# A change to a kernel

A Trainium2 kernel in Tile for eight cores. Each change is traced through the code before it is run; then its result is given, and at the end why.

## The inputs

From the reference program:

~~~python
D_MODEL = 2048
BATCH = 1
SEQ = 512
DEPTH = 1
POOL_WINDOWS = (2, 4, 8, 16)
POOL_GROUPS = 4
POOL_GROUP_DIM = D_MODEL // 16
POOL_WIDTH = POOL_GROUPS * POOL_GROUP_DIM
GDN_HEAD_DIM = 128
GDN_HEADS = (3 * D_MODEL // 8) // GDN_HEAD_DIM
GDN_WIDTH = GDN_HEADS * GDN_HEAD_DIM
GDN_CONV = 4
GDN_CHUNK = 64
LRU_BLOCK_DIM = 128
LRU_WIDTH = D_MODEL - POOL_WIDTH - GDN_WIDTH
LRU_BLOCKS = LRU_WIDTH // LRU_BLOCK_DIM
LRU_CONV = 4
LRU_C = 8.0
IN_SIZES = (POOL_WIDTH, GDN_WIDTH, GDN_WIDTH, GDN_WIDTH, GDN_WIDTH, GDN_HEADS, GDN_HEADS, LRU_WIDTH, LRU_WIDTH)
IN_COLS = POOL_WIDTH + 4 * GDN_WIDTH + 2 * GDN_HEADS + 2 * LRU_WIDTH
D_FF = 3 * D_MODEL
FFN_CONV = 3
EPS = 1e-6
kernel_name = 'hymba_pool_gdn_rglru_convffn'
~~~

The reference program's inputs, by name, type and shape, before any split over the cores:

~~~text
x: bfloat16 [1, 512, 2048]
norm1_w: bfloat16 [1, 2048]
w_in: bfloat16 [1, 2048, 5132]
pool_w: bfloat16 [1, 4, 128, 128]
pool_b: bfloat16 [1, 4, 128]
pool_scale: bfloat16 [1, 512]
gdn_conv_w: bfloat16 [1, 4, 2304]
gdn_a_log: bfloat16 [1, 6]
gdn_dt_bias: bfloat16 [1, 6]
gdn_norm_w: bfloat16 [1, 128]
lru_conv_w: bfloat16 [1, 4, 768]
lru_conv_b: bfloat16 [1, 768]
lru_wa: bfloat16 [1, 6, 128, 128]
lru_ba: bfloat16 [1, 768]
lru_wx: bfloat16 [1, 6, 128, 128]
lru_bx: bfloat16 [1, 768]
lru_lambda: bfloat16 [1, 768]
w_out: bfloat16 [1, 2048, 2048]
norm2_w: bfloat16 [1, 2048]
ffn_up: bfloat16 [1, 2048, 12288]
ffn_conv_w: bfloat16 [1, 3, 6144]
ffn_down: bfloat16 [1, 6144, 2048]
final_norm_w: bfloat16 [2048]
~~~

## The kernel

This version passes the check below. Parts that the changes do not touch are left out, as marked.

~~~python
import numpy as np
import ml_dtypes
from concourse import mybir
import concourse.bass as bass
from concourse.mybir import AluOpType as A, ActivationFunctionType as F
BF = mybir.dt.bfloat16
F32 = mybir.dt.float32
GROUPS = [list(range(8))]
ALL8 = ("core_a", "core_b", "hbm")
LEVELS = (1, 2, 4, 8, 16, 32, 64)
EPS = 1e-6
def input_shard_spec():
    return {
        "x": (None, ALL8, None),
        "w_out": (None, None, ALL8),
        "ffn_down": (None, ALL8, None),
        "ffn_conv_w": (None, None, ALL8),
    }
def const_tables():
    p = np.arange(128)[:, None]
    q = np.arange(128)[None, :]
    ident = (p == q)
# ... lines 23 to 34 left out
    for a in range(64):
        for b in range(64):
            if a % 16 == b % 16:
                m16[a, b] = 1
    absel = np.zeros((12, 6, 2), np.float32)
    for h in range(6):
        absel[h, h, 0] = 1
        absel[6 + h, h, 1] = 1
    band = np.zeros((4, 128, 3, 128))
    for g, w in enumerate((2, 4, 8, 16)):
        for t in range(128):
            for s in range(max(0, t - w + 1), t + 1):
                band[g, s, 0, t] += 1.0 / min(t + 1, w)
                band[g, s, 1, t] += 1.0 / w
            for s in range(t - w + 1, 0):
                band[g, 128 + s, 2, t] += 1.0 / w
            band[g, t, 0, t] -= 1
            band[g, t, 1, t] -= 1
    return dict(cb1=cb1, cb2=cb2, sel=sel.astype(ml_dtypes.bfloat16), m16=m16, absel=absel,
                band=band.astype(ml_dtypes.bfloat16))
def kernel(tc, ins, outs):
    nc = tc.nc
    out = outs[0][0]
    V, S, G, T = nc.vector, nc.scalar, nc.gpsimd, nc.tensor
    dma = nc.sync.dma_start
    tabs = {k: nc.inline_tensor(v, name="tab_" + k) for k, v in const_tables().items()}
    pid = nc.sync.partition_id()
    h6 = pid % 6
    p4 = pid % 4
    win = ins["w_in"][0].rearrange("(k p) f -> p k f", p=128)
    up = ins["ffn_up"][0].rearrange("(k p) f -> p k f", p=128)
    with (
        tc.sbuf_pool(name="keep", bufs=1) as keep,
        tc.psum_pool(name="ps", bufs=1) as pp,
        tc.manual_schedule(engines={mybir.EngineType.Activation, mybir.EngineType.SP, mybir.EngineType.PE}),
    ):
        cnt = [0]
        def bank(i, dtype=F32, shape=None):
            cnt[0] += 1
            if shape is None:
                shape = [128, 512] if dtype == F32 else [128, 1024]
            return pp.tile(shape, dtype, name="bk%d_%d" % (i, cnt[0]), tag="bank%d" % i)
        rot = [0]
        def mm(dtype=F32, shape=None):
            rot[0] = (rot[0] + 1) % 4
            return bank(rot[0], dtype, shape)
        kt = lambda shape, dtype, name: keep.tile(shape, dtype, name=name, tag=name)
        cb1 = kt([128, 2, 128], BF, "cb1")
        ident, trib = cb1[:, 0, :], cb1[:, 1, :]
# ... lines 84 to 90 left out
        prmB = kt([25, 128], BF, "prmB")
        n1r = kt([16, 128], BF, "n1r")
        n1 = kt([128, 16], F32, "n1")
        PA = kt([128, 16], F32, "PA")
        PT = kt([128, 25], F32, "PT")
        y2_all = kt([128, 2, 8, 512], BF, "y2_all")
        yl_all, yp_all = y2_all[:, 0], y2_all[:, 1]
        n2r = kt([2, 128], BF, "n2r")
        yg_all = kt([128, 8, 512], BF, "yg_all")
        x1_all = [kt([128, 8, 512], BF, "x1_all%d" % m) for m in range(2)]
        ss_all = kt([8, 512], F32, "ss_all")
        xr64 = kt([64, 8, 256], BF, "xr64")
        xo = kt([64, 8, 256], BF, "xo")
        wout = kt([128, 16, 256], BF, "wout")
# ... lines 105 to 107 left out
        early = early_cm.__enter__()
        shared = {"xt": "P0", "dua": "P0", "la": "P0", "ssr": "P0", "dla": "P1", "lnt_q": "P1",
                  "m2": "P1", "sq": "P2", "tr": "P2", "nth": "P3", "wab": "P3",
                  "lnm": "P4", "lno": "P4", "lnt_k": "P4", "bi": "P5", "x1q": "P5", "zl": "P5",
                  "w_k": "W0", "w_gr": "W0", "w_q": "W1", "w_z": "W1", "w_v": "W2", "w_pool": "W2",
                  "sqt_q": "sqt_k", "rk_q": "rk_k", "uT": "s_k", "u": "tq", "dT": "tv", "osq": "tz", "og": "zc_", "hh": "ti"}
        et = lambda shape, dtype, name: early.tile(shape, dtype, name=name, tag=shared.get(name, name))
        xt = et([128, 1024], BF, "xt")
        wab = et([128, 16, 12], BF, "wab")
        wb = {n: et([128, 16, 128], BF, "w_" + n) for n in ("q", "k", "v", "xr")}
        cb2 = et([128, 13, 128], BF, "cb2")
        band = et([128, 3, 128], BF, "band")
        poolw = et([128, 128], BF, "poolw")
        wawx = et([128, 2, 128], BF, "wawx")
        alog = et([128, 2], BF, "alog")
        hTm = [et([128, 4, 2, 64], BF, "hTm%d" % i) for i in range(2)]
        hT = [et([128, 8, 8, 64], BF, "hT%d" % i) for i in range(2)]
        ab_all = et([12, 8, 64], F32, "ab_all")
        rs = et([128, 8, 64], F32, "rs")
# ... lines 127 to 129 left out
        S.dma_start(out=cb1[:], in_=tabs["cb1"][:, :, :])
        S.dma_start(out=n1r[:], in_=ins["norm1_w"][0].rearrange("(k p) -> k p", p=128))
        S.preload_act_table_set("natural_log_exp_and_others")
        c0 = 128 * h6
        dma(out=wab[:], in_=win[:, :, 3584:3596])
        dma(out=wb["k"][:], in_=win[:, :, bass.ds(1280 + 128 * h6, 128)])
        dma(out=prmA[0:12, :], in_=ins["gdn_conv_w"][0].rearrange("t (j h c) -> t j h c", j=3, c=128)[:, :, bass.ds(h6, 1), :].rearrange("t j a c -> (t j a) c"))
        dma(out=prmA[12:16, :], in_=ins["lru_conv_w"][0][:, bass.ds(c0, 128)])
        dma(out=absel[:], in_=tabs["absel"][:, bass.ds(h6, 1), :].rearrange("p a b -> p (a b)"))
        dma(out=alog[:, 0:1], in_=ins["gdn_a_log"][0:1, bass.ds(h6, 1)].partition_broadcast(128).rearrange("p a b -> p (a b)"))
        dma(out=alog[:, 1:2], in_=ins["gdn_dt_bias"][0:1, bass.ds(h6, 1)].partition_broadcast(128).rearrange("p a b -> p (a b)"))
        def load_up(gv, i, t):
            dma(out=t[:], in_=up[:, :, bass.ds(6144 * gv + 256 * i + 768 * pid, 256)])
        def load_w(name, src):
            wb[name] = et([128, 16, 128], BF, "w_" + name)
            dma(out=wb[name][:], in_=src)
# ... lines 146 to 152 left out
        eps1, one1, lnhalf, lnq, eps4 = (eps_t[:, i:i + 1] for i in range(5))
# ... lines 154 to 158 left out
        sems = iter(cc.sems)
        def bcast(dst, src, **kw):
            s = next(sems)
            inc = cc.remote_dma_broadcast_einops(dst, src, remote_sem=s, **kw)
            cc.wait_inc(s, inc, acquire=[dst])
# ... lines 164 to 191 left out
        for k in range(16):
            T.matmul(psab[0:12, 0:64], lhsT=wab[:, k, :], rhs=hTm[(k % 8) // 4][:, k % 4, k // 8, :], start=(k == 0), stop=(k == 15))
        abm = et([12, 64], F32, "abm")
        V.tensor_tensor(abm[:], psab[0:12, 0:64], rso[0:12, :], A.mult)
        bcast(ab_all[:], abm[:], repeat="R p f -> S p R f")
        rsf = rs[:].rearrange("p r f -> p (r f)")
        V.tensor_copy(wb["q"][0:1, 0, 0:1], hTm[1][0:1, 0, 0, 0:1])
        dma(out=wb["q"][:], in_=win[:, :, bass.ds(512 + 128 * h6, 128)])
        dma(out=cb2[:], in_=tabs["cb2"][:, :, :])
        dma(out=wb["v"][:], in_=win[:, :, bass.ds(2048 + 128 * h6, 128)])
        for r, nm in ((1, "lru_conv_b"), (2, "lru_ba"), (3, "lru_bx"), (4, "lru_lambda")):
            dma(out=prmB[r:r + 1, :], in_=ins[nm][0:1, bass.ds(c0, 128)])
        dma(out=prmB[0:1, :], in_=ins["gdn_norm_w"][0:1, :])
        dma(out=wb["xr"][:], in_=win[:, :, bass.ds(3596 + 128 * h6, 128)])
        dma(out=prmB[5:6, :], in_=ins["pool_b"][0][bass.ds(p4, 1), :])
        dma(out=prmB[6:7, :], in_=ins["pool_scale"][0:1, bass.ds(128 * p4, 128)])
        dma(out=prmB[7:25, :], in_=ins["ffn_conv_w"][0].rearrange("t (m c) -> (t m) c", c=128))
        dma(out=wawx[:, 0, :], in_=ins["lru_wa"][0][bass.ds(h6, 1)].rearrange("a p c -> (a p) c"))
        dma(out=wawx[:, 1, :], in_=ins["lru_wx"][0][bass.ds(h6, 1)].rearrange("a p c -> (a p) c"))
        dma(out=xr64[:], in_=xin.rearrange("r (s f) -> r s f", s=8))
# ... lines 212 to 220 left out
        col = lambda i: PT[:, i:i + 1]
# ... lines 222 to 225 left out
        pj = {}
        korder = [k for i in range(2) for k in range(16) if (k % 8) // 4 == i]
        def proj_part(n, a, b):
            if a == 0:
                pj[n] = mm()
            for i in range(a, b):
                k = korder[i]
                T.matmul(pj[n][:], lhsT=wb[n][:, k, :], rhs=hT[(k % 8) // 4][:, :, (k % 4) * 2 + k // 8, :], start=(i == 0), stop=(i == 15))
        def evac_raw(n):
            V.tensor_tensor(raw[n][:, 3:515], pj[n][:], rsf, A.mult)
        pcv_ = {}
        def conv4(name, j):
            p = mm()
            for t in range(4):
                T.matmul(p[:], lhsT=dg[:, 4 * j + t, :], rhs=raw[name][:, t:t + 512], start=(t == 0), stop=(t == 3))
            pcv_[name] = p
        units = []
        def add_proj(n, done):
            for a in range(0, 16, 4):
                units.append(lambda a=a: (proj_part(n, a, a + 4), done() if a == 12 else None))
        add_proj("q", lambda: (evac_raw("q"), load_w("z", win[:, :, bass.ds(2816 + 128 * h6, 128)])))
        units.append(lambda: conv4("q", 0))
        def v_done():
            evac_raw("v")
            load_w("pool", win[:, :, bass.ds(128 * p4, 128)])
            dma(out=band[:], in_=tabs["band"][bass.ds(p4, 1)].rearrange("a p b c -> (a p) b c"))
            dma(out=poolw[:], in_=ins["pool_w"][0][bass.ds(p4, 1)].rearrange("a p c -> (a p) c"))
            dma(out=wout[:], in_=ins["w_out"][0].rearrange("(k p) f -> p k f", p=128))
            dma(out=n2r[:], in_=ins["norm2_w"][0].rearrange("(k p) -> k p", p=128)[bass.ds(2 * pid, 2), :])
            dma(out=sel[:], in_=tabs["sel"][:, :, :])
            dma(out=m16[:], in_=tabs["m16"][0:64, :])
            for gv in range(2):
                load_up(gv, 0, upw[gv][0])
        add_proj("v", v_done)
        units.append(lambda: conv4("v", 2))
        add_proj("xr", lambda: evac_raw("xr"))
        units.append(lambda: conv4("xr", 3))
        xc = et([128, 512], BF, "xc")
        pg2 = {}
        def gates():
            for i, n in enumerate(("r", "i")):
                pg2[n] = mm()
                T.matmul(pg2[n][:], lhsT=wawx[:, i, :], rhs=xc[:], start=True, stop=True)
        units.append(gates)
        gr = et([128, 512], BF, "gr")
        zz = et([128, 512], BF, "zz")
        zc_ = et([128, 512], F32, "zc_")
        def z_done():
            V.tensor_tensor(zz[:], pj["z"][:], rsf, A.mult)
            G.tensor_scalar(zc_[:], zz[:], -1.0, 80.0, A.mult, A.min)
        add_proj("gr", lambda: V.tensor_tensor(gr[:], pj["gr"][:], rsf, A.mult))
        add_proj("z", z_done)
        ui = [0]
        def fill(n):
            for _ in range(n):
                units[ui[0]]()
                ui[0] += 1
        proj_part("k", 0, 12)
# ... lines 284 to 295 left out
        XA, XN, AB, E1, L1, SPL, GG, GC, GL, NB, EB, BE, EG, KBS, KDS, EGL, VBS, GH = range(18)
# ... lines 297 to 303 left out
        S.activation(gcol(E1), gcol(AB), F.Exp, scale=-1.0)
        S.activation(gcol(EB), gcol(NB), F.Exp)
        S.activation(gcol(L1), gcol(E1), F.Ln, bias=one1)
# ... lines 307 to 313 left out
        V.reciprocal(gcol(BE), gcol(EB))
        V.tensor_copy(gb[:, 2, :], gcol(BE))
        conv4("k", 1)
        fill(1)
        pg = bank(5)
        for i in range(2):
            T.matmul(pg[:, 0:4], lhsT=trib, rhs=gb[:, i, :], start=(i == 0), stop=(i == 1))
# ... lines 321 to 332 left out
        S.preload_act_table_set("natural_log_exp_and_others")
        def l2norm_a(n, src, bk):
            sqt = et([128, 512], BF, "sqt_" + n)
            V.tensor_tensor(sqt[:], src[:], src[:], A.mult)
            pss = bank(bk) if bk is not None else mm()
            T.matmul(pss[:], lhsT=ones, rhs=sqt[:], start=True, stop=True)
            return pss
        def l2norm_b(n, src, pss, eps, b=None):
            lnt = et([128, 512], F32, "lnt_" + n)
            S.activation(lnt[:], pss[:], F.Ln, bias=eps)
            rk = et([128, 512], BF, "rk_" + n)
            if b is None:
                S.activation(rk[:], lnt[:], F.Exp, scale=-0.5)
            else:
                S.activation(rk[:], lnt[:], F.Exp, scale=-0.5, bias=b)
            o = et([128, 512], BF, "n_" + n)
            V.tensor_tensor(o[:], src[:], rk[:], A.mult)
            return o
# ... lines 351 to 358 left out
        DU = et([128, 4, 128], BF, "DU")
        DL = et([128, 4, 128], BF, "DL")
        DUb = et([128, 4, 128], BF, "DUb")
        DLb = et([128, 4, 128], BF, "DLb")
        DUi = et([128, 4, 128], BF, "DUi")
        eGr = et([128, 512], BF, "eGr")
        bc4 = lambda m: m.unsqueeze(1).to_broadcast([128, 4, 128])
        kT = l2norm_b("k", sk, pssk, eps1)
# ... lines 367 to 380 left out
        UB, LB = {}, {}
# ... lines 382 to 384 left out
        U = et([128, 4, 128], BF, "U")
        L = et([128, 4, 128], BF, "L")
        R = et([128, 4, 128], BF, "R")
        Rt = et([128, 4, 128], BF, "Rt")
        LB[64] = L
        def blocks(e, b):
            i = LEVELS.index(b)
            e.tensor_tensor(LB[b][:], L[:], bc4(cb2[:, 7 + i, :]), A.mult)
            e.tensor_tensor(UB[b][:], U[:], bc4(cb2[:, i, :]), A.mult)
# ... lines 394 to 402 left out
        blocks(V, 32)
        V.memset(L[0:64, :, :], 0.0)
        V.memset(L[64:128, :, 64:128], 0.0)
        fill(1)
        pkt = bank(7, BF)
        for n in range(4):
            c = slice(128 * n, 128 * n + 128)
            T.transpose(pkt[:, c], kT[:, c], ident)
        V.tensor_tensor(gcol(KDS), gcol(GL), gcol(GC), A.subtract)
# ... lines 412 to 418 left out
        kv = et([128, 4, 256], BF, "kv")
        kd = et([128, 4, 128], BF, "kd")
        egI = et([128, 4, 128], BF, "egI")
        pb3 = lambda i: gs[:, i, :].unsqueeze(2).to_broadcast([128, 4, 128])
        def inv_level(b, f1, f2, act=()):
            last = b == 64
            rows = R[:].rearrange("p n (j two b) -> p n j two b", two=2, b=b)
            rowst = Rt[:].rearrange("p n (j two b) -> p n j two b", two=2, b=b)
            py = bank(4, F32)
            pyv = py[:, 0:256].rearrange("p (n j b) -> p n j b", n=4, b=b)
            for n in range(4):
                T.matmul(pyv[:, n], lhsT=LB[b][:, n, :], rhs=rows[:, n, :, 1, :], start=True, stop=True)
            y = et([128, 4, 64], BF, "y%d" % (LEVELS.index(b) % 2))
            S.activation(y[:].rearrange("p n f -> p (n f)"), py[:, 0:256], F.Copy)
            if not last:
                pz = bank(5, F32)
                pzv = pz[:, 0:256].rearrange("p (n j b) -> p n j b", n=4, b=b)
                for n in range(4):
                    T.matmul(pzv[:, n], lhsT=UB[b][:, n, :], rhs=rowst[:, n, :, 0, :], start=True, stop=True)
                z = et([128, 4, 64], BF, "z%d" % (LEVELS.index(b) % 2))
                V.tensor_copy(z[:].rearrange("p n f -> p (n f)"), pz[:, 0:256])
            fill(f1)
            p1 = bank(6, F32)
            for n in range(4):
                T.matmul(p1[:, 64 * n:64 * n + 64], lhsT=Rt[:, n, :], rhs=y[:, n, :], start=True, stop=True)
            if not last:
                p2 = bank(7, F32)
                for n in range(4):
                    T.matmul(p2[:, 64 * n:64 * n + 64], lhsT=R[:, n, :], rhs=z[:, n, :], start=True, stop=True)
            V.tensor_tensor(rows[:, :, :, 1, :], rows[:, :, :, 1, :],
                            p1[:, 0:256].rearrange("p (n j b) -> p n j b", n=4, b=b), A.subtract)
            if not last:
                V.tensor_tensor(rowst[:, :, :, 0, :], rowst[:, :, :, 0, :],
                                p2[:, 0:256].rearrange("p (n j b) -> p n j b", n=4, b=b), A.subtract)
            fill(f2)
        tq, q2, tv, v2 = (et([128, 512], BF, n) for n in ("tq", "q2", "tv", "v2"))
        inv_level(2, 1, 1)
        S.preload_act_table_set("gelu_apprx_tanh_and_others")
        S.activation(tq[:], pcv_["q"][:], F.Tanh, scale=0.5)
        V.scalar_tensor_tensor(q2[:], tq[:], 1.0, pcv_["q"][:], A.add, A.mult)
        G.tensor_tensor(kv[:, :, 0:128], ktok[:], pb3(KBS), A.mult)
        G.tensor_tensor(kd[:], ktok[:], pb3(KDS), A.mult)
# ... lines 461 to 465 left out
        lp = et([128, 8], F32, "lp")
        hb = et([128, 4], F32, "hb")
        V.tensor_scalar(lp[:, 0:1], col(4), -1.0, None, A.mult)
        V.tensor_tensor(lp[:, 1:2], lp[:, 0:1], col(4), A.max)
        V.tensor_scalar(hb[:, 0:2], PT[:, 2:4], 0.5, None, A.mult)
        inv_level(4, 1, 1)
        inv_level(8, 1, 1)
        S.activation(tv[:], pcv_["v"][:], F.Tanh, scale=0.5)
        V.scalar_tensor_tensor(v2[:], tv[:], 1.0, pcv_["v"][:], A.add, A.mult)
        S.preload_act_table_set("natural_log_exp_and_others")
        pssq = l2norm_a("q", q2, None)
        inv_level(16, 1, 1)
        qT = l2norm_b("q", q2, pssq, eps4, lnq)
        S.activation(lp[:, 2:3], lp[:, 1:2], F.Exp, scale=-1.0)
        S.activation(lp[:, 3:4], lp[:, 2:3], F.Ln, bias=one1)
        V.scalar_tensor_tensor(lp[:, 4:5], lp[:, 0:1], 0.0, lp[:, 3:4], A.max, A.add)
        V.tensor_scalar(lp[:, 5:6], lp[:, 4:5], -4.0, None, A.mult)
        V.tensor_scalar(lp[:, 6:7], lp[:, 4:5], 4.0, None, A.mult)
        qd = et([128, 512], BF, "qd")
        G.tensor_tensor(qd[:], qT[:], eGr[:], A.mult)
        pvt = mm(BF)
        for n in range(4):
            c = slice(128 * n, 128 * n + 128)
            T.transpose(pvt[:, c], v2[:, c], ident)
        V.tensor_tensor(kv[:, :, 128:256], pvt[:, 0:512].rearrange("p (n t) -> p n t", n=4), pb3(VBS), A.mult)
        inv_level(32, 1, 1)
        S.activation(xc[:], pcv_["xr"][:], F.Identity, bias=col(1))
        S.preload_act_table_set("gelu_apprx_tanh_and_others")
        pat = mm()
        for n in range(4):
            c = slice(128 * n, 128 * n + 128)
            T.matmul(pat[:, c], lhsT=kT[:, c], rhs=qT[:, c], start=True, stop=True)
        att = et([128, 4, 128], BF, "att")
        V.tensor_tensor(att[:], pat[:].rearrange("p (n t) -> p n t", n=4), DUi[:], A.mult)
        inv_level(64, 1, 1)
        tr = et([128, 512], F32, "tr")
        ti = et([128, 512], BF, "ti")
        nth = et([128, 512], F32, "nth")
        S.activation(tr[:], pg2["r"][:], F.Tanh, scale=0.5, bias=hb[:, 0:1])
        S.activation(ti[:], pg2["i"][:], F.Tanh, scale=0.5, bias=hb[:, 1:2])
        ixc = et([128, 512], BF, "ixc")
        V.scalar_tensor_tensor(ixc[:], ti[:], 1.0, xc[:], A.add, A.mult)
        pw = [bank(4), bank(5)]
        wcu = et([128, 4, 256], BF, "wcu")
        for n in range(4):
            T.matmul(pw[n // 2][:, 256 * (n % 2):256 * (n % 2) + 256], lhsT=R[:, n, :], rhs=kv[:, n, :], start=True, stop=True)
        S.activation(wcu[:, 0:2, :], pw[0][:].rearrange("p (n t) -> p n t", n=2), F.Copy)
        V.tensor_copy(wcu[:, 2:4, :], pw[1][:].rearrange("p (n t) -> p n t", n=2))
        wc = lambda n: wcu[:, n, 0:128]
        uc = lambda n: wcu[:, n, 128:256]
        S.activation(nth[:], tr[:], F.Tanh, scale=lp[:, 6:7], bias=lp[:, 6:7])
        fill(1)
        pA = bank(6)
        AT = et([128, 2, 128], BF, "AT")
        for n in (1, 2):
# ... lines 521 to 523 left out
        SS = et([128, 3, 128], BF, "SS")
        def state(n):
            T.matmul(st_ps[n][:, 0:128], lhsT=kd[:, n, :], rhs=uc(n), start=True, stop=(n == 0))
            if n:
                T.matmul(st_ps[n][:, 0:128], lhsT=AT[:, n - 1, :], rhs=SS[:, n - 1, :], start=False, stop=True)
            S.activation(SS[:, n, :], st_ps[n][:, 0:128], F.Copy)
        state(0)
        pQ = bank(5)
        for n in range(1, 4):
            T.matmul(pQ[:, 128 * n - 128:128 * n], lhsT=wc(n), rhs=att[:, n, :], start=True, stop=True)
        Qe = et([128, 3, 128], BF, "Qe")
        V.tensor_tensor(Qe[:], qd[:, 128:512].rearrange("p (n t) -> p n t", n=3), pQ[:, 0:384].rearrange("p (n t) -> p n t", n=3), A.subtract)
        fill(1)
        state(1)
        fill(1)
        state(2)
        ggr = et([128, 512], BF, "ggr")
        S.activation(ggr[:], gr[:], F.Gelu_apprx_tanh)
        S.preload_act_table_set("natural_log_exp_and_others")
        la = et([128, 512], F32, "la")
        S.activation(la[:], tr[:], F.Exp, scale=lp[:, 5:6], bias=lp[:, 5:6])
        fill(1)
        po = bank(6)
        for n in range(4):
            c = slice(128 * n, 128 * n + 128)
            T.matmul(po[:, c], lhsT=uc(n), rhs=att[:, n, :], start=True, stop=(n == 0))
            if n:
                T.matmul(po[:, c], lhsT=SS[:, n - 1, :], rhs=Qe[:, n - 1, :], start=False, stop=True)
        m2 = et([128, 512], F32, "m2")
        V.tensor_tensor(m2[:], la[:], la[:], A.mult)
        V.scalar_tensor_tensor(m2[:], m2[:], 1.0, nth[:], A.add, A.mult)
        V.tensor_scalar(m2[:], m2[:], 1e-18, None, A.max)
        osq = et([128, 512], BF, "osq")
        S.activation(osq[:], po[:], F.Square)
        mh = et([128, 512], BF, "mh")
        lnm = et([128, 512], F32, "lnm")
        S.activation(lnm[:], m2[:], F.Ln)
        S.activation(mh[:], lnm[:], F.Exp, scale=0.5, bias=lnhalf)
        V.memset(mh[:, 0:1], 0.5)
        bi = et([128, 512], F32, "bi")
        G.tensor_tensor(bi[:], mh[:], ixc[:], A.mult)
        hh = et([128, 512], BF, "hh")
        V.tensor_tensor_scan(hh[:], la[:], bi[:], 0.0, A.mult, A.add)
        yl = et([128, 512], BF, "yl")
        yp = et([128, 512], BF, "yp")
        V.tensor_tensor(yl[:], hh[:], ggr[:], A.mult)
        bcast(xo[:], xr64[:], rearrange="R p S f -> S p R f")
        bcast(yl_all, yl[:], repeat="R p f -> S p R f")
        fill(1)
        pon = bank(5)
        T.matmul(pon[:], lhsT=ones, rhs=osq[:], start=True, stop=True)
        fill(2)
        assert ui[0] == len(units)
        lno = et([128, 512], F32, "lno")
        ro = et([128, 512], BF, "ro")
        S.activation(lno[:], pon[:], F.Ln, scale=1.0 / 128, bias=eps1)
        S.activation(ro[:], lno[:], F.Exp, scale=-0.5)
        ze = et([128, 512], F32, "zl")
        gz = et([128, 512], BF, "gz")
        S.activation(zc_[:], zc_[:], F.Exp)
        S.activation(ze[:], zc_[:], F.Ln, bias=one1)
        S.activation(gz[:], ze[:], F.Exp, scale=-1.0)
        og = et([128, 512], BF, "ogt")
        V.tensor_tensor(og[:], po[:], ro[:], A.mult)
        V.tensor_scalar(zz[:], zz[:], col(0), None, A.mult)
        V.tensor_tensor(og[:], og[:], zz[:], A.mult)
        yg = et([128, 512], BF, "yg")
        V.tensor_tensor(yg[:], og[:], gz[:], A.mult)
        bcast(yg_all[:], yg[:], repeat="R p f -> S p R f")
        proj_part("pool", 0, 16)
        uT = et([128, 512], BF, "uT")
        V.tensor_tensor(uT[:], pj["pool"][:], rsf, A.mult)
        po1 = [bank(6), bank(7)]
        def out_lru(m):
            mc = slice(128 * m, 128 * m + 128)
            for j in range(6):
                T.matmul(po1[m][:], lhsT=wout[:, 10 + j, mc], rhs=yl_all[:, j, :], start=(j == 0), stop=False)
        def out_res(m):
            mc = slice(128 * m, 128 * m + 128)
            for r in range(8):
                T.matmul(po1[m][:, 64 * r:64 * r + 64], lhsT=xo[:, r, mc], rhs=ident[0:64, 0:64], start=False, stop=False)
        def out_more(m, src, base, n, stop):
            mc = slice(128 * m, 128 * m + 128)
            for j in range(n):
                T.matmul(po1[m][:], lhsT=wout[:, base + j, mc], rhs=src[:, j, :], start=False, stop=(stop and j == n - 1))
        out_lru(0)
        pu = mm(BF)
        for n in range(4):
            T.transpose(pu[:, 128 * n:128 * n + 128], uT[:, 128 * n:128 * n + 128], ident)
        u = et([128, 4, 128], BF, "u")
        V.tensor_copy(u[:], pu[:, 0:512].rearrange("p (n c) -> p n c", n=4))
        out_lru(1)
        pd = mm()
        for n in range(4):
            c = slice(128 * n, 128 * n + 128)
            T.matmul(pd[:, c], lhsT=u[:, n, :], rhs=band[:, 0 if n == 0 else 1, :], start=True, stop=(n == 0))
            if n:
                T.matmul(pd[:, c], lhsT=u[:, n - 1, :], rhs=band[:, 2, :], start=False, stop=True)
        dT = et([128, 512], BF, "dT")
        S.activation(dT[:], pd[:], F.Copy)
        out_res(0)
        py_ = mm()
        T.matmul(py_[:], lhsT=poolw[:], rhs=dT[:], start=True, stop=True)
        V.tensor_scalar(yp[:], py_[:], col(5), col(6), A.add, A.mult)
        bcast(yp_all, yp[:], repeat="R p f -> S p R f")
        out_res(1)
        x1s = [et([128, 512], BF, "x1s%d" % m) for m in range(2)]
        x1q = et([128, 2, 512], BF, "x1q")
        n2col = et([128, 2], F32, "n2col")
        pn2 = bank(5, BF)
        T.transpose(pn2[:, 0:2], n2r[:], ident[0:2, 0:2])
        V.tensor_copy(n2col[:], pn2[:, 0:2])
        out_more(0, yg_all, 4, 6, False)
        out_more(1, yg_all, 4, 6, False)
        for m in range(2):
            out_more(m, yp_all, 0, 4, True)
            S.activation(x1s[m][:], po1[m][:], F.Copy, scale=n2col[:, m:m + 1])
            bcast(x1_all[m][:], x1s[m][:], repeat="R p f -> S p R f")
            V.tensor_copy(x1T[:, m, :], po1[m][:])
            V.tensor_tensor(x1q[:, m, :], x1T[:, m, :], x1T[:, m, :], A.mult)
        pq = bank(4)
# ... lines 645 to 653 left out
        lt = lambda shape, dtype, name: late.tile(shape, dtype, name=name, tag=name)
        down = lt([128, 6, 2048], BF, "down")
        for gv in range(2):
            for i in (1, 2):
                upw[gv][i] = lt([128, 16, 256], BF, "upw%d_%d" % (gv, i))
        y2f = y2_all[:].rearrange("p a r f -> p (a r f)")
        e3 = [y2f[:, 2048 * i:2048 * i + 2048] for i in range(4)]
        e4 = [lt([64, 8, 512], BF, "e4_%d" % i) for i in range(4)]
        fnw = lt([64, 512], BF, "fnw")
# ... lines 663 to 666 left out
        dma(out=down[:], in_=ins["ffn_down"][0].rearrange("(k p) f -> p k f", p=128))
# ... lines 668 to 683 left out
        pf = {}
        def up_mm(f, gv, m):
            for r in range(8):
                T.matmul(pf[f, gv][:], lhsT=upw[gv][f // 2][:, 2 * r + m, 128 * (f % 2):128 * (f % 2) + 128], rhs=x1_all[m][:, r, :],
                         start=(m == 0 and r == 0), stop=(m == 1 and r == 7))
# ... lines 689 to 708 left out
            vv = lt([128, 512], BF, "vv%d" % (f % 2))
            V.tensor_tensor(vv[:], pgv[1][:], r2[:], A.mult)
            V.tensor_tensor(act[f][:], vv[:], gl[:], A.mult)
        vpid = nc.vector.partition_id()
        with tc.collective(replica_groups=GROUPS, shared_outs=e3 + [t[:] for t in e4], sems=8) as cc:
            sems = iter(cc.sems)
            outv = out.rearrange("(t R i) (j f) -> t j i R f", t=4, R=8, j=4)
            S.preload_act_table_set("natural_log_exp_and_others")
            parts, fins = {}, {}
            def down_mm(t, j):
                if j == 0:
                    parts[t] = lt([128, 2048], BF, "part%d" % (t % 2))
                part = parts[t]
                p = bank(j)
                for f in range(6):
                    T.matmul(p[:], lhsT=act[f][:, 128 * t:128 * t + 128], rhs=down[:, f, 512 * j:512 * j + 512],
                             start=(f == 0), stop=(f == 5))
                if j % 2:
                    S.activation(part[:, 512 * j:512 * j + 512], p[:], F.Copy)
                else:
                    V.tensor_copy(part[:, 512 * j:512 * j + 512], p[:])
            def send(t):
                part = parts[t]
                own = part[:, bass.ds(vpid * 256, 256)]
                V.tensor_tensor(own, own, x1r[:, t, :], A.add)
                s = next(sems)
                inc = cc.remote_dma_broadcast_einops(e3[t], part[:], remote_sem=s, rearrange="R (S i) f -> S (R i) f")
                cc.wait_inc(s, inc, acquire=[e3[t]])
            def final_a(t):
                pf = fins[t] = bank(4 + 2 * (t % 2))
                for j in range(4):
                    T.matmul(pf[0:64, :], lhsT=sel[:, j, :], rhs=e3[t][:, 512 * j:512 * j + 512], start=(j == 0), stop=(j == 3))
                fs = lt([64, 4], F32, "fs%d" % t)
                fsq = lt([64, 512], BF, "fsq%d" % (t % 2))
                S.activation(fsq[:], pf[0:64, :], F.Square, accum_out=fs[:, 0:1])
                fins[t] = (pf, fs)
            def final_b(t):
                pf, fs = fins[t]
                pf2 = bank(5 + 2 * (t % 2))
# ... lines 748 to 769 left out
~~~

## The check

Each version is built for the chip and then run in the instruction-level simulator with its race detector on. The run must end, and the outputs must be finite and agree with the reference within bounds. A version can fail by a data race, a semaphore race, a deadlock, NaN or inf, wrong values, a read of memory that it has not written, or a refusal by the build. The simulator fills memory that was never written with NaN and refuses most reads of bytes that still belong to an earlier tile. Tile gives a tile its slot at its first write; tiles of one tag take their slots in the order in which the code first writes them, while other ready work may be reordered; a deadlock over slots is found when the kernel is built.

## Change 1, to the kernel above

~~~diff
--- before.py
+++ after.py
@@ -40,16 +40,13 @@
     for h in range(6):
         absel[h, h, 0] = 1
         absel[6 + h, h, 1] = 1
-    band = np.zeros((4, 128, 3, 128))
-    for g, w in enumerate((2, 4, 8, 16)):
-        for t in range(128):
+    band = np.zeros((8, 128, 3, 256))
+    for c in range(8):
+        w, base, t0 = (2, 4, 8, 16)[c % 4], 192 * (c // 4), 256 * (c // 4)
+        for t in range(t0, t0 + 256):
             for s in range(max(0, t - w + 1), t + 1):
-                band[g, s, 0, t] += 1.0 / min(t + 1, w)
-                band[g, s, 1, t] += 1.0 / w
-            for s in range(t - w + 1, 0):
-                band[g, 128 + s, 2, t] += 1.0 / w
-            band[g, t, 0, t] -= 1
-            band[g, t, 1, t] -= 1
+                band[c, (s - base) % 128, (s - base) // 128, t - t0] += 1.0 / min(t + 1, w)
+            band[c, (t - base) % 128, (t - base) // 128, t - t0] -= 1
     return dict(cb1=cb1, cb2=cb2, sel=sel.astype(ml_dtypes.bfloat16), m16=m16, absel=absel,
                 band=band.astype(ml_dtypes.bfloat16))
 def kernel(tc, ins, outs):
@@ -61,6 +58,9 @@
     pid = nc.sync.partition_id()
     h6 = pid % 6
     p4 = pid % 4
+    thalf = nc.tensor.partition_id() // 4
+    vpid = nc.vector.partition_id()
+    vhalf = vpid // 4
     win = ins["w_in"][0].rearrange("(k p) f -> p k f", p=128)
     up = ins["ffn_up"][0].rearrange("(k p) f -> p k f", p=128)
     with (
@@ -93,8 +93,9 @@
         n1 = kt([128, 16], F32, "n1")
         PA = kt([128, 16], F32, "PA")
         PT = kt([128, 25], F32, "PT")
-        y2_all = kt([128, 2, 8, 512], BF, "y2_all")
-        yl_all, yp_all = y2_all[:, 0], y2_all[:, 1]
+        y2_all = kt([128, 16, 512], BF, "y2_all")
+        yl_all = y2_all[:, 0:8]
+        yp_all = y2_all[:, 8:12].rearrange("p a f -> p (a f)").rearrange("p (r t) -> p r t", r=8)
         n2r = kt([2, 128], BF, "n2r")
         yg_all = kt([128, 8, 512], BF, "yg_all")
         x1_all = [kt([128, 8, 512], BF, "x1_all%d" % m) for m in range(2)]
@@ -108,15 +109,15 @@
         early = early_cm.__enter__()
         shared = {"xt": "P0", "dua": "P0", "la": "P0", "ssr": "P0", "dla": "P1", "lnt_q": "P1",
                   "m2": "P1", "sq": "P2", "tr": "P2", "nth": "P3", "wab": "P3",
-                  "lnm": "P4", "lno": "P4", "lnt_k": "P4", "bi": "P5", "x1q": "P5", "zl": "P5",
-                  "w_k": "W0", "w_gr": "W0", "w_q": "W1", "w_z": "W1", "w_v": "W2", "w_pool": "W2",
-                  "sqt_q": "sqt_k", "rk_q": "rk_k", "uT": "s_k", "u": "tq", "dT": "tv", "osq": "tz", "og": "zc_", "hh": "ti"}
+                  "lnm": "P4", "lno": "P4", "lnt_k": "P4", "bi": "P5", "x1q": "P5", "zl": "P5", "yp": "tq",
+                  "w_k": "W0", "w_gr": "W0", "w_q": "W1", "w_z": "W1", "w_xr": "W2", "w_pool": "W2",
+                  "sqt_q": "sqt_k", "rk_q": "rk_k", "uT": "s_k", "u": "sqt_k", "dT": "tv", "osq": "tz", "og": "zc_", "hh": "ti"}
         et = lambda shape, dtype, name: early.tile(shape, dtype, name=name, tag=shared.get(name, name))
         xt = et([128, 1024], BF, "xt")
         wab = et([128, 16, 12], BF, "wab")
         wb = {n: et([128, 16, 128], BF, "w_" + n) for n in ("q", "k", "v", "xr")}
         cb2 = et([128, 13, 128], BF, "cb2")
-        band = et([128, 3, 128], BF, "band")
+        band = et([128, 3, 256], BF, "band")
         poolw = et([128, 128], BF, "poolw")
         wawx = et([128, 2, 128], BF, "wawx")
         alog = et([128, 2], BF, "alog")
@@ -195,14 +196,14 @@
         V.tensor_tensor(abm[:], psab[0:12, 0:64], rso[0:12, :], A.mult)
         bcast(ab_all[:], abm[:], repeat="R p f -> S p R f")
         rsf = rs[:].rearrange("p r f -> p (r f)")
-        V.tensor_copy(wb["q"][0:1, 0, 0:1], hTm[1][0:1, 0, 0, 0:1])
+        V.tensor_copy(wb["q"][0:1, 0, 0:1], abm[0:1, 0:1])
         dma(out=wb["q"][:], in_=win[:, :, bass.ds(512 + 128 * h6, 128)])
         dma(out=cb2[:], in_=tabs["cb2"][:, :, :])
-        dma(out=wb["v"][:], in_=win[:, :, bass.ds(2048 + 128 * h6, 128)])
+        dma(out=wb["xr"][:], in_=win[:, :, bass.ds(3596 + 128 * h6, 128)])
         for r, nm in ((1, "lru_conv_b"), (2, "lru_ba"), (3, "lru_bx"), (4, "lru_lambda")):
             dma(out=prmB[r:r + 1, :], in_=ins[nm][0:1, bass.ds(c0, 128)])
         dma(out=prmB[0:1, :], in_=ins["gdn_norm_w"][0:1, :])
-        dma(out=wb["xr"][:], in_=win[:, :, bass.ds(3596 + 128 * h6, 128)])
+        dma(out=wb["v"][:], in_=win[:, :, bass.ds(2048 + 128 * h6, 128)])
         dma(out=prmB[5:6, :], in_=ins["pool_b"][0][bass.ds(p4, 1), :])
         dma(out=prmB[6:7, :], in_=ins["pool_scale"][0:1, bass.ds(128 * p4, 128)])
         dma(out=prmB[7:25, :], in_=ins["ffn_conv_w"][0].rearrange("t (m c) -> (t m) c", c=128))
@@ -245,10 +246,10 @@
                 units.append(lambda a=a: (proj_part(n, a, a + 4), done() if a == 12 else None))
         add_proj("q", lambda: (evac_raw("q"), load_w("z", win[:, :, bass.ds(2816 + 128 * h6, 128)])))
         units.append(lambda: conv4("q", 0))
-        def v_done():
-            evac_raw("v")
+        def xr_done():
+            evac_raw("xr")
             load_w("pool", win[:, :, bass.ds(128 * p4, 128)])
-            dma(out=band[:], in_=tabs["band"][bass.ds(p4, 1)].rearrange("a p b c -> (a p) b c"))
+            dma(out=band[:], in_=tabs["band"][bass.ds(pid, 1)].rearrange("a p b c -> (a p) b c"))
             dma(out=poolw[:], in_=ins["pool_w"][0][bass.ds(p4, 1)].rearrange("a p c -> (a p) c"))
             dma(out=wout[:], in_=ins["w_out"][0].rearrange("(k p) f -> p k f", p=128))
             dma(out=n2r[:], in_=ins["norm2_w"][0].rearrange("(k p) -> k p", p=128)[bass.ds(2 * pid, 2), :])
@@ -256,9 +257,7 @@
             dma(out=m16[:], in_=tabs["m16"][0:64, :])
             for gv in range(2):
                 load_up(gv, 0, upw[gv][0])
-        add_proj("v", v_done)
-        units.append(lambda: conv4("v", 2))
-        add_proj("xr", lambda: evac_raw("xr"))
+        add_proj("xr", xr_done)
         units.append(lambda: conv4("xr", 3))
         xc = et([128, 512], BF, "xc")
         pg2 = {}
@@ -266,15 +265,29 @@
             for i, n in enumerate(("r", "i")):
                 pg2[n] = mm()
                 T.matmul(pg2[n][:], lhsT=wawx[:, i, :], rhs=xc[:], start=True, stop=True)
-        units.append(gates)
+        add_proj("v", lambda: evac_raw("v"))
+        units.append(lambda: conv4("v", 2))
         gr = et([128, 512], BF, "gr")
         zz = et([128, 512], BF, "zz")
         zc_ = et([128, 512], F32, "zc_")
         def z_done():
             V.tensor_tensor(zz[:], pj["z"][:], rsf, A.mult)
-            G.tensor_scalar(zc_[:], zz[:], -1.0, 80.0, A.mult, A.min)
+            V.tensor_scalar(zc_[:], zz[:], -1.0, 80.0, A.mult, A.min)
         add_proj("gr", lambda: V.tensor_tensor(gr[:], pj["gr"][:], rsf, A.mult))
         add_proj("z", z_done)
+        uT = et([128, 320], BF, "uT")
+        def pool_part(a, b):
+            if a == 0:
+                pj["pool"] = mm()
+            for i in range(a, b):
+                k = korder[i]
+                T.matmul(pj["pool"][:, 0:320], lhsT=wb["pool"][:, k, :], rhs=hT[(k % 8) // 4][:, bass.ds(3 * thalf, 5), (k % 4) * 2 + k // 8, :],
+                         start=(i == 0), stop=(i == 15))
+            if b == 16:
+                V.tensor_tensor(uT[:].rearrange("p (r f) -> p r f", r=5), pj["pool"][:, 0:320].rearrange("p (r f) -> p r f", r=5),
+                                rs[:, bass.ds(3 * vhalf, 5), :], A.mult)
+        for a in range(0, 16, 4):
+            units.append(lambda a=a: pool_part(a, a + 4))
         ui = [0]
         def fill(n):
             for _ in range(n):
@@ -314,7 +327,7 @@
         V.reciprocal(gcol(BE), gcol(EB))
         V.tensor_copy(gb[:, 2, :], gcol(BE))
         conv4("k", 1)
-        fill(1)
+        fill(2)
         pg = bank(5)
         for i in range(2):
             T.matmul(pg[:, 0:4], lhsT=trib, rhs=gb[:, i, :], start=(i == 0), stop=(i == 1))
@@ -403,7 +416,7 @@
         blocks(V, 32)
         V.memset(L[0:64, :, :], 0.0)
         V.memset(L[64:128, :, 64:128], 0.0)
-        fill(1)
+        fill(2)
         pkt = bank(7, BF)
         for n in range(4):
             c = slice(128 * n, 128 * n + 128)
@@ -452,6 +465,7 @@
                                 p2[:, 0:256].rearrange("p (n j b) -> p n j b", n=4, b=b), A.subtract)
             fill(f2)
         tq, q2, tv, v2 = (et([128, 512], BF, n) for n in ("tq", "q2", "tv", "v2"))
+        fill(1)
         inv_level(2, 1, 1)
         S.preload_act_table_set("gelu_apprx_tanh_and_others")
         S.activation(tq[:], pcv_["q"][:], F.Tanh, scale=0.5)
@@ -469,35 +483,10 @@
         V.tensor_tensor(lp[:, 1:2], lp[:, 0:1], col(4), A.max)
         V.tensor_scalar(hb[:, 0:2], PT[:, 2:4], 0.5, None, A.mult)
         inv_level(4, 1, 1)
+        S.activation(xc[:], pcv_["xr"][:], F.Identity, bias=col(1))
+        pssq = l2norm_a("q", q2, None)
         inv_level(8, 1, 1)
-        S.activation(tv[:], pcv_["v"][:], F.Tanh, scale=0.5)
-        V.scalar_tensor_tensor(v2[:], tv[:], 1.0, pcv_["v"][:], A.add, A.mult)
-        S.preload_act_table_set("natural_log_exp_and_others")
-        pssq = l2norm_a("q", q2, None)
-        inv_level(16, 1, 1)
-        qT = l2norm_b("q", q2, pssq, eps4, lnq)
-        S.activation(lp[:, 2:3], lp[:, 1:2], F.Exp, scale=-1.0)
-        S.activation(lp[:, 3:4], lp[:, 2:3], F.Ln, bias=one1)
-        V.scalar_tensor_tensor(lp[:, 4:5], lp[:, 0:1], 0.0, lp[:, 3:4], A.max, A.add)
-        V.tensor_scalar(lp[:, 5:6], lp[:, 4:5], -4.0, None, A.mult)
-        V.tensor_scalar(lp[:, 6:7], lp[:, 4:5], 4.0, None, A.mult)
-        qd = et([128, 512], BF, "qd")
-        G.tensor_tensor(qd[:], qT[:], eGr[:], A.mult)
-        pvt = mm(BF)
-        for n in range(4):
-            c = slice(128 * n, 128 * n + 128)
-            T.transpose(pvt[:, c], v2[:, c], ident)
-        V.tensor_tensor(kv[:, :, 128:256], pvt[:, 0:512].rearrange("p (n t) -> p n t", n=4), pb3(VBS), A.mult)
-        inv_level(32, 1, 1)
-        S.activation(xc[:], pcv_["xr"][:], F.Identity, bias=col(1))
-        S.preload_act_table_set("gelu_apprx_tanh_and_others")
-        pat = mm()
-        for n in range(4):
-            c = slice(128 * n, 128 * n + 128)
-            T.matmul(pat[:, c], lhsT=kT[:, c], rhs=qT[:, c], start=True, stop=True)
-        att = et([128, 4, 128], BF, "att")
-        V.tensor_tensor(att[:], pat[:].rearrange("p (n t) -> p n t", n=4), DUi[:], A.mult)
-        inv_level(64, 1, 1)
+        gates()
         tr = et([128, 512], F32, "tr")
         ti = et([128, 512], BF, "ti")
         nth = et([128, 512], F32, "nth")
@@ -505,6 +494,31 @@
         S.activation(ti[:], pg2["i"][:], F.Tanh, scale=0.5, bias=hb[:, 1:2])
         ixc = et([128, 512], BF, "ixc")
         V.scalar_tensor_tensor(ixc[:], ti[:], 1.0, xc[:], A.add, A.mult)
+        inv_level(16, 1, 1)
+        S.activation(tv[:], pcv_["v"][:], F.Tanh, scale=0.5)
+        V.scalar_tensor_tensor(v2[:], tv[:], 1.0, pcv_["v"][:], A.add, A.mult)
+        S.preload_act_table_set("natural_log_exp_and_others")
+        inv_level(32, 1, 1)
+        qT = l2norm_b("q", q2, pssq, eps4, lnq)
+        qd = et([128, 512], BF, "qd")
+        G.tensor_tensor(qd[:], qT[:], eGr[:], A.mult)
+        pvt = mm(BF)
+        for n in range(4):
+            c = slice(128 * n, 128 * n + 128)
+            T.transpose(pvt[:, c], v2[:, c], ident)
+        V.tensor_tensor(kv[:, :, 128:256], pvt[:, 0:512].rearrange("p (n t) -> p n t", n=4), pb3(VBS), A.mult)
+        S.activation(lp[:, 2:3], lp[:, 1:2], F.Exp, scale=-1.0)
+        S.activation(lp[:, 3:4], lp[:, 2:3], F.Ln, bias=one1)
+        V.scalar_tensor_tensor(lp[:, 4:5], lp[:, 0:1], 0.0, lp[:, 3:4], A.max, A.add)
+        V.tensor_scalar(lp[:, 5:6], lp[:, 4:5], -4.0, None, A.mult)
+        V.tensor_scalar(lp[:, 6:7], lp[:, 4:5], 4.0, None, A.mult)
+        inv_level(64, 1, 1)
+        pat = mm()
+        for n in range(4):
+            c = slice(128 * n, 128 * n + 128)
+            T.matmul(pat[:, c], lhsT=kT[:, c], rhs=qT[:, c], start=True, stop=True)
+        att = et([128, 4, 128], BF, "att")
+        V.tensor_tensor(att[:], pat[:].rearrange("p (n t) -> p n t", n=4), DUi[:], A.mult)
         pw = [bank(4), bank(5)]
         wcu = et([128, 4, 256], BF, "wcu")
         for n in range(4):
@@ -513,7 +527,11 @@
         V.tensor_copy(wcu[:, 2:4, :], pw[1][:].rearrange("p (n t) -> p n t", n=2))
         wc = lambda n: wcu[:, n, 0:128]
         uc = lambda n: wcu[:, n, 128:256]
+        la = et([128, 512], F32, "la")
+        S.activation(la[:], tr[:], F.Exp, scale=lp[:, 5:6], bias=lp[:, 5:6])
+        S.preload_act_table_set("gelu_apprx_tanh_and_others")
         S.activation(nth[:], tr[:], F.Tanh, scale=lp[:, 6:7], bias=lp[:, 6:7])
+        ggr = et([128, 512], BF, "ggr")
         fill(1)
         pA = bank(6)
         AT = et([128, 2, 128], BF, "AT")
@@ -528,6 +546,7 @@
                 T.matmul(st_ps[n][:, 0:128], lhsT=AT[:, n - 1, :], rhs=SS[:, n - 1, :], start=False, stop=True)
             S.activation(SS[:, n, :], st_ps[n][:, 0:128], F.Copy)
         state(0)
+        S.activation(ggr[:], gr[:], F.Gelu_apprx_tanh)
         pQ = bank(5)
         for n in range(1, 4):
             T.matmul(pQ[:, 128 * n - 128:128 * n], lhsT=wc(n), rhs=att[:, n, :], start=True, stop=True)
@@ -535,13 +554,13 @@
         V.tensor_tensor(Qe[:], qd[:, 128:512].rearrange("p (n t) -> p n t", n=3), pQ[:, 0:384].rearrange("p (n t) -> p n t", n=3), A.subtract)
         fill(1)
         state(1)
+        S.preload_act_table_set("natural_log_exp_and_others")
         fill(1)
         state(2)
-        ggr = et([128, 512], BF, "ggr")
-        S.activation(ggr[:], gr[:], F.Gelu_apprx_tanh)
-        S.preload_act_table_set("natural_log_exp_and_others")
-        la = et([128, 512], F32, "la")
-        S.activation(la[:], tr[:], F.Exp, scale=lp[:, 5:6], bias=lp[:, 5:6])
+        m2 = et([128, 512], F32, "m2")
+        V.tensor_tensor(m2[:], la[:], la[:], A.mult)
+        V.scalar_tensor_tensor(m2[:], m2[:], 1.0, nth[:], A.add, A.mult)
+        V.tensor_scalar(m2[:], m2[:], 1e-18, None, A.max)
         fill(1)
         po = bank(6)
         for n in range(4):
@@ -549,94 +568,87 @@
             T.matmul(po[:, c], lhsT=uc(n), rhs=att[:, n, :], start=True, stop=(n == 0))
             if n:
                 T.matmul(po[:, c], lhsT=SS[:, n - 1, :], rhs=Qe[:, n - 1, :], start=False, stop=True)
-        m2 = et([128, 512], F32, "m2")
-        V.tensor_tensor(m2[:], la[:], la[:], A.mult)
-        V.scalar_tensor_tensor(m2[:], m2[:], 1.0, nth[:], A.add, A.mult)
-        V.tensor_scalar(m2[:], m2[:], 1e-18, None, A.max)
-        osq = et([128, 512], BF, "osq")
-        S.activation(osq[:], po[:], F.Square)
         mh = et([128, 512], BF, "mh")
         lnm = et([128, 512], F32, "lnm")
         S.activation(lnm[:], m2[:], F.Ln)
         S.activation(mh[:], lnm[:], F.Exp, scale=0.5, bias=lnhalf)
         V.memset(mh[:, 0:1], 0.5)
+        osq = et([128, 512], BF, "osq")
+        S.activation(osq[:], po[:], F.Square)
         bi = et([128, 512], F32, "bi")
         G.tensor_tensor(bi[:], mh[:], ixc[:], A.mult)
         hh = et([128, 512], BF, "hh")
         V.tensor_tensor_scan(hh[:], la[:], bi[:], 0.0, A.mult, A.add)
         yl = et([128, 512], BF, "yl")
-        yp = et([128, 512], BF, "yp")
         V.tensor_tensor(yl[:], hh[:], ggr[:], A.mult)
         bcast(xo[:], xr64[:], rearrange="R p S f -> S p R f")
-        bcast(yl_all, yl[:], repeat="R p f -> S p R f")
         fill(1)
         pon = bank(5)
         T.matmul(pon[:], lhsT=ones, rhs=osq[:], start=True, stop=True)
-        fill(2)
-        assert ui[0] == len(units)
+        ze = et([128, 512], F32, "zl")
+        gz = et([128, 512], BF, "gz")
+        S.activation(zc_[:], zc_[:], F.Exp)
+        S.activation(ze[:], zc_[:], F.Ln, bias=one1)
         lno = et([128, 512], F32, "lno")
         ro = et([128, 512], BF, "ro")
         S.activation(lno[:], pon[:], F.Ln, scale=1.0 / 128, bias=eps1)
         S.activation(ro[:], lno[:], F.Exp, scale=-0.5)
-        ze = et([128, 512], F32, "zl")
-        gz = et([128, 512], BF, "gz")
-        S.activation(zc_[:], zc_[:], F.Exp)
-        S.activation(ze[:], zc_[:], F.Ln, bias=one1)
         S.activation(gz[:], ze[:], F.Exp, scale=-1.0)
+        V.tensor_scalar(zz[:], zz[:], col(0), None, A.mult)
         og = et([128, 512], BF, "ogt")
-        V.tensor_tensor(og[:], po[:], ro[:], A.mult)
-        V.tensor_scalar(zz[:], zz[:], col(0), None, A.mult)
-        V.tensor_tensor(og[:], og[:], zz[:], A.mult)
+        V.tensor_tensor(og[:], po[:], zz[:], A.mult)
+        V.tensor_tensor(og[:], og[:], ro[:], A.mult)
         yg = et([128, 512], BF, "yg")
         V.tensor_tensor(yg[:], og[:], gz[:], A.mult)
+        bcast(yl_all, yl[:], repeat="R p f -> S p R f")
         bcast(yg_all[:], yg[:], repeat="R p f -> S p R f")
-        proj_part("pool", 0, 16)
-        uT = et([128, 512], BF, "uT")
-        V.tensor_tensor(uT[:], pj["pool"][:], rsf, A.mult)
+        fill(2)
+        assert ui[0] == len(units), (ui[0], len(units))
         po1 = [bank(6), bank(7)]
         def out_lru(m):
             mc = slice(128 * m, 128 * m + 128)
             for j in range(6):
-                T.matmul(po1[m][:], lhsT=wout[:, 10 + j, mc], rhs=yl_all[:, j, :], start=(j == 0), stop=False)
+                T.matmul(po1[m][:], lhsT=wout[:, 10 + j, mc], rhs=yl_all[:, j, :], start=False, stop=False)
         def out_res(m):
             mc = slice(128 * m, 128 * m + 128)
             for r in range(8):
-                T.matmul(po1[m][:, 64 * r:64 * r + 64], lhsT=xo[:, r, mc], rhs=ident[0:64, 0:64], start=False, stop=False)
+                T.matmul(po1[m][:, 64 * r:64 * r + 64], lhsT=xo[:, r, mc], rhs=ident[0:64, 0:64], start=True, stop=False)
         def out_more(m, src, base, n, stop):
             mc = slice(128 * m, 128 * m + 128)
             for j in range(n):
-                T.matmul(po1[m][:], lhsT=wout[:, base + j, mc], rhs=src[:, j, :], start=False, stop=(stop and j == n - 1))
+                T.matmul(po1[m][:], lhsT=wout[:, base + j, mc], rhs=src(j), start=False, stop=(stop and j == n - 1))
+        out_res(0)
+        pu = mm(BF)
+        for n in range(3):
+            w = 128 if n < 2 else 64
+            T.transpose(pu[0:w, 128 * n:128 * n + 128], uT[:, 128 * n:128 * n + w], ident)
+        u = et([128, 3, 128], BF, "u")
+        V.tensor_copy(u[:, 0:2], pu[:, 0:256].rearrange("p (n c) -> p n c", n=2))
+        V.tensor_copy(u[0:64, 2], pu[0:64, 256:384])
+        out_res(1)
+        pd = mm()
+        for n in range(3):
+            w = 128 if n < 2 else 64
+            T.matmul(pd[:, 0:256], lhsT=u[0:w, n, :], rhs=band[0:w, n, :], start=(n == 0), stop=(n == 2))
+        dT = et([128, 256], BF, "dT")
+        S.activation(dT[:], pd[:, 0:256], F.Copy)
         out_lru(0)
-        pu = mm(BF)
-        for n in range(4):
-            T.transpose(pu[:, 128 * n:128 * n + 128], uT[:, 128 * n:128 * n + 128], ident)
-        u = et([128, 4, 128], BF, "u")
-        V.tensor_copy(u[:], pu[:, 0:512].rearrange("p (n c) -> p n c", n=4))
+        py_ = mm()
+        T.matmul(py_[:, 0:256], lhsT=poolw[:], rhs=dT[:], start=True, stop=True)
+        yp = et([128, 256], BF, "yp")
+        V.tensor_scalar(yp[:], py_[:, 0:256], col(5), col(6), A.add, A.mult)
+        bcast(yp_all, yp[:], repeat="R p f -> S p R f")
         out_lru(1)
-        pd = mm()
-        for n in range(4):
-            c = slice(128 * n, 128 * n + 128)
-            T.matmul(pd[:, c], lhsT=u[:, n, :], rhs=band[:, 0 if n == 0 else 1, :], start=True, stop=(n == 0))
-            if n:
-                T.matmul(pd[:, c], lhsT=u[:, n - 1, :], rhs=band[:, 2, :], start=False, stop=True)
-        dT = et([128, 512], BF, "dT")
-        S.activation(dT[:], pd[:], F.Copy)
-        out_res(0)
-        py_ = mm()
-        T.matmul(py_[:], lhsT=poolw[:], rhs=dT[:], start=True, stop=True)
-        V.tensor_scalar(yp[:], py_[:], col(5), col(6), A.add, A.mult)
-        bcast(yp_all, yp[:], repeat="R p f -> S p R f")
-        out_res(1)
         x1s = [et([128, 512], BF, "x1s%d" % m) for m in range(2)]
         x1q = et([128, 2, 512], BF, "x1q")
         n2col = et([128, 2], F32, "n2col")
         pn2 = bank(5, BF)
         T.transpose(pn2[:, 0:2], n2r[:], ident[0:2, 0:2])
         V.tensor_copy(n2col[:], pn2[:, 0:2])
-        out_more(0, yg_all, 4, 6, False)
-        out_more(1, yg_all, 4, 6, False)
+        out_more(0, lambda j: yg_all[:, j, :], 4, 6, False)
+        out_more(1, lambda j: yg_all[:, j, :], 4, 6, False)
         for m in range(2):
-            out_more(m, yp_all, 0, 4, True)
+            out_more(m, lambda j: yp_all.rearrange("p (h g) t -> p g h t", h=2)[:, j], 0, 4, True)
             S.activation(x1s[m][:], po1[m][:], F.Copy, scale=n2col[:, m:m + 1])
             bcast(x1_all[m][:], x1s[m][:], repeat="R p f -> S p R f")
             V.tensor_copy(x1T[:, m, :], po1[m][:])
@@ -656,7 +668,7 @@
         for gv in range(2):
             for i in (1, 2):
                 upw[gv][i] = lt([128, 16, 256], BF, "upw%d_%d" % (gv, i))
-        y2f = y2_all[:].rearrange("p a r f -> p (a r f)")
+        y2f = y2_all[:].rearrange("p a f -> p (a f)")
         e3 = [y2f[:, 2048 * i:2048 * i + 2048] for i in range(4)]
         e4 = [lt([64, 8, 512], BF, "e4_%d" % i) for i in range(4)]
         fnw = lt([64, 512], BF, "fnw")
@@ -709,7 +721,6 @@
             vv = lt([128, 512], BF, "vv%d" % (f % 2))
             V.tensor_tensor(vv[:], pgv[1][:], r2[:], A.mult)
             V.tensor_tensor(act[f][:], vv[:], gl[:], A.mult)
-        vpid = nc.vector.partition_id()
         with tc.collective(replica_groups=GROUPS, shared_outs=e3 + [t[:] for t in e4], sems=8) as cc:
             sems = iter(cc.sems)
             outv = out.rearrange("(t R i) (j f) -> t j i R f", t=4, R=8, j=4)
~~~

### Trace

1. Hunks, in order.
 - `const_tables`: `band` becomes [8,128,3,256], indexed by core, with `base` 0 or 192.
 - Top of `kernel`: `thalf`, `vpid`, `vhalf` are added.
 - `y2_all` becomes [128,16,512]; `yl_all` is rows 0:8 and `yp_all` rows 8:12 viewed as (r,t).
 - Tags: `yp` to "tq", `w_xr` to "W2", `w_v` to its own tag, `u` to "sqt_k". `band` becomes [128,3,256].
 - Weight loads: `xr` and `v` change places, and the q-load probe copies from `abm`.
 - Units: order is now q, xr, v, gr, z, pool; `gates` is no longer a unit; `zc_` moves to V.
 - Fills: two become `fill(2)` and one `fill(1)` is added.
 - Inversion: `xc`, `pssq`, `gates`, tr/ti, tv, qT and `pat` move between `inv_level` calls. This touches `mm()` banks 0 to 3.
 - State and output: la, nth, ggr, m2 and og are reordered; pool works on 256 tokens; `out_res` now starts banks 6 and 7 and `out_lru` follows.
 - Late: `y2f` gets a new rearrange, and the later `vpid` is removed.

2. `band` and the half split. For c=4 to 7, base=192 and t0=256. The widest window reaches back to s=241, and (241-192)//128=0; the last is t=511, and 319//128=2. The index stays below 3. `bass.ds(3 * thalf, 5)` takes chunks 3..7, tokens 192..511, which is 320 columns and matches `pj["pool"][:, 0:320]`. For c<4, tokens 0..319 cover t<256. `rs[:, bass.ds(3 * vhalf, 5), :]` covers the same tokens. Consistent.

3. `y2_all`. `yp_all` holds 4·512=2048 columns, equal to 8·256. The view "(h g) t -> p g h t" at j picks cores j and j+4, halves 0 and 1, giving 512 tokens in order. `y2f` is 16·512=8192 columns, equal to 4·2048. Rows 12:16 are not read before `e3` is filled by the sends. The bytes per partition equal the old 2·8·512, so space does not grow here.

4. Tags. `w_pool` follows `w_xr` in W2, and `xr_done` loads it after `evac_raw("xr")`. `uT` takes the `s_k` slot at unit 27, after kT has read `sk`. `u` takes `sqt_k` after `sqt_q`, whose reader is the `pssq` matmul. `yp` in the `tq` slot comes after `q2` has read `tq`. All readers precede in the code.

5. Unit count. Old units: 5 (q)+5 (v)+5 (xr)+1 (gates)+4 (gr)+4 (z)=24. Old printed fills: 1+1+12+5+2=21, so 3 hidden fills satisfy the assert. Where are they? In the old code `xc` reads `pcv_["xr"]` (unit 15) after `inv_level(32)`, when the printed fills give 2+10=12; so all 3 hidden fills come earlier. No lines are left out between `inv_level(4)` and that point, so they precede `inv_level(4)`. New units: 15+4+4+4=27; new fills: 2+2+1+12+5+2+3=27. The assert holds.

6. Availability. After `inv_level(2)`, 5+3+2=10 units are done: q four, conv q, xr four, conv xr. `tq` reads `pcv_["q"]`, which is present. After `inv_level(4)` 12 are done, so `xc` finds `pcv_["xr"]`. Units 11 and 12 are v's first two parts. `inv_level(8)` runs 13 and 14 (v evacuated), and `inv_level(16)` runs 15 (conv v) and 16 (first part of gr). `tv` then finds `pcv_["v"]`. Each name exists when used.

7. Banks of `mm()`. `rot[0] = (rot[0] + 1) % 4` with `bufs=1` gives one tile per bank at a time. Call the bank of `pssq = l2norm_a("q", q2, None)` X. Subsequent `mm()` calls, all in printed lines:
 - `gates()` r: X+1
 - `gates()` i: X+2
 - unit 15, `conv4("v", 2)`: X+3
 - unit 16, `pj["gr"] = mm()`: X+4 = X modulo 4.
 So gr's projection takes the slot of `pssq`. Has `pssq` been read by then? Its reader is `S.activation(lnt[:], pss[:], F.Ln, bias=eps)` inside `qT = l2norm_b("q", q2, pssq, eps4, lnq)`, which now stands after `inv_level(32, 1, 1)`. It has not.

8. Does anything let the reader run first? The first gr matmul needs X released, which needs the Ln. `manual_schedule` names Activation, SP and PE, read here as holding those engines to code order. On PE, unit 16 runs in `fill(f2)` at the end of `inv_level(16)`, ahead of every matmul of `inv_level(32)`. On Activation, `S.activation(y[:]..., py[:, 0:256], F.Copy)` of `inv_level(32)` comes before the Ln. That copy reads `py`, written by `inv_level(32)` matmuls that sit behind the gr matmul on PE. The Trainium skill's PSUM page states that matmuls start and complete in program order and that the ScalarE queue is strict FIFO, so neither queue passes the blocked head. Cycle: gr matmul waits for Ln, Ln for the y copy, the y copy for the py matmul, and that for the gr matmul.

9. Was the old order free of it? There `pssq` came after `inv_level(8)` with 11 units done. `inv_level(16)` ran units 12 and 13, parts of xr with no `mm()`, and the Ln followed at once. The new order both delays the Ln by one level and adds four `mm()` calls in between.

10. Other rotations after X: `pvt` X+5 reuses r's bank (read by tr); unit 20, z, X+6 reuses i's (read by ti); `pat` X+7 reuses conv v's (read by tv, v2); pool's part at unit 24, X+8, reuses gr's (evacuated at unit 19). All their readers come earlier in the code. Only X collides.

11. `out_res` and written bits. For r=0..7 each matmul has `start=True` on 64 columns of one bank. By the Trainium skill's PSUM page, a `first_mm` clears the bits of the whole 2 KiB bank on the written quadrants. After r=7, only columns 448..511 have their bits set. `out_lru` then runs with `start=False`: j=0 overwrites columns 0..447 and adds only on the last 64. The residual of seven of eight row blocks is lost from `po1`. On a chip that would be a finite wrong result.

12. Pool operands. `T.transpose(pu[0:w, ...], uT[:, 128n:128n+w], ident)` for n=2 writes 64 partitions; `u[0:64, 2]` and `band[0:64, 2]` read only those 64. `pd` starts at n=0 over all 256 columns and accumulates the same range, so it adds correctly. `zc_` on V reads SBUF `zz`, which is legal.

13. Weighing. Two faults are found. The slot cycle over `pssq`'s bank appears when instructions are scheduled, before any value is computed, and it holds whatever the starting value of `rot`, since four calls always wrap. The fault of step 11 would show only if the run reached `out_res`. The forecast is a deadlock, likely reported by the build.

Verdict before the run: it deadlocks (chance of passing: 3 in 100).

### Result

The version deadlocked.

~~~text
concourse.bass_interp.DeadlockException: Deadlock detected!
Tile bk1_42_666 (needed by I-667, InstMatmult from kernel.py::234) is waiting for a slot of tag 'bank1' of pool 'ps' (bufs=1); all of that tag's slots are held by bk1_30_587.
If the tiles on a line above must be live at the same time, raise bufs= for their tag or give some of them another tag.
Core 0, ins I-668, InstMatmult from kernel.py::234 deadlocked waiting for instruction I-667, InstMatmult from kernel.py::234 to start in instruction I-668
Core 0, ins I-669, InstMatmult from kernel.py::234 deadlocked waiting for instruction I-668, InstMatmult from kernel.py::234 to start in instruction I-669
Core 0, ins I-675, InstMatmult from kernel.py::443 deadlocked waiting for instruction I-670, InstMatmult from kernel.py::234 to start in instruction I-675
Core 0, ins I-676, InstMatmult from kernel.py::443 deadlocked waiting for instruction I-675, InstMatmult from kernel.py::443 to start in instruction I-676
Core 0, ins I-677, InstMatmult from kernel.py::443 deadlocked waiting for instruction I-676, InstMatmult from kernel.py::443 to start in instruction I-677
Core 0, ins I-678, InstMatmult from kernel.py::443 deadlocked waiting for instruction I-677, InstMatmult from kernels/tile_own_a
~~~

## Trying a fix

Steps 7 to 9 found it: bk1_30_587 is `pssq`, bk1_42_666 is `pj["gr"]`, and the line 443 waits are `inv_level(32)`. Allocating `pssq` after `inv_level(16)` breaks the cycle. Step 11's fault needs `start=(r == 0)` in `out_res`. The message is cut.

~~~diff
--- before.py
+++ after.py
@@ -485,5 +485,4 @@
         inv_level(4, 1, 1)
         S.activation(xc[:], pcv_["xr"][:], F.Identity, bias=col(1))
-        pssq = l2norm_a("q", q2, None)
         inv_level(8, 1, 1)
         gates()
@@ -499,4 +498,5 @@
         V.scalar_tensor_tensor(v2[:], tv[:], 1.0, pcv_["v"][:], A.add, A.mult)
         S.preload_act_table_set("natural_log_exp_and_others")
+        pssq = l2norm_a("q", q2, None)
         inv_level(32, 1, 1)
         qT = l2norm_b("q", q2, pssq, eps4, lnq)
@@ -613,5 +613,5 @@
             mc = slice(128 * m, 128 * m + 128)
             for r in range(8):
-                T.matmul(po1[m][:, 64 * r:64 * r + 64], lhsT=xo[:, r, mc], rhs=ident[0:64, 0:64], start=True, stop=False)
+                T.matmul(po1[m][:, 64 * r:64 * r + 64], lhsT=xo[:, r, mc], rhs=ident[0:64, 0:64], start=(r == 0), stop=False)
         def out_more(m, src, base, n, stop):
             mc = slice(128 * m, 128 * m + 128)
~~~

gr now takes the bank of v's evacuated projection, and `pssq` that of gate r, read by `tr`. Until the Ln only units 17 and 18 run, without `mm()`; pool, four calls after `pssq`, follows the Ln. The fill count is unchanged. In `out_res`, blocks 1 to 7 find clear bits and overwrite, then `out_lru` adds everywhere. What remains is a fault in the pool half split or the reordered broadcasts, neither yet run. Chance of passing: 82 in 100.

The patched version passed the check.

The pass confirms that the printed order has no slot cycle left and that the outputs agree with the reference; the patched version was not run on a chip. The patch cures both faults and gives up only the early start of q's sum of squares, ahead of `inv_level(8)`. No run tested `start=(r == 0)` alone, so it rests on the rule for written bits.

## Why change 1 failed

A tile in a single-slot rotation of four must have its reader queued before whatever the fourth later `mm()` call holds up. This comes from `bufs=1`, the `% 4` in `mm()` and the code order of `manual_schedule`. Before the change the only fill units between `pssq` and its Ln were two xr parts, with no `mm()`.

The second fault never showed in a run. By the Trainium skill's page "PSUM — Partial Sum Buffer", a start clears the written bits of the whole bank in the quadrants written, so no start may fall in those quadrants between a column block's first matmul and the last one that adds onto it. Where all blocks are filled first and added onto afterwards, as in the changed `out_res` and `out_lru`, that leaves one start, on the bank's first matmul. The old `pd` could start each block because each block was finished before the next start. The old kernel kept to this: `out_lru` started the bank over all 512 columns and `out_res` only added.

On a chip. The build stops while the instructions are being ordered, so no program exists and nothing reaches a chip.

The trace in hindsight. The forecast of a deadlock was right. Steps 7 and 8 decided it. The recount gives 27 units and 27 fills.

Step 5 inferred three fills in left-out lines from the assert, and the order of the tiles in the message fits that. Step 8 took `manual_schedule` to hold PE and Activation to code order; the wait of I-675 for I-670 bears this out for PE. The printed part of the message names no Activation instruction, so for that engine the reading rests on the code.

Step 11 named a second fault, which the deadlock hid.

To carry over. When a change moves the reader of a rotating single-slot PSUM tile later, writes the tile earlier, or puts more allocations between the two, count every allocation from that rotation between the tile's write and its reader, including those inside deferred fill units, and check whether the reader's engine must first pass work queued behind the reusing matmul.
